# A change to a kernel

A Trainium2 kernel in Tile for eight cores. Each change is traced through the code before it is run; then its result is given, and at the end why.

## The inputs

From the reference program:

~~~python
D_MODEL = 1024
BATCH = 1
SEQ = 1024
DEPTH = 1
N_MIXERS = 4
GROUP_WIDTH = D_MODEL // N_MIXERS
N_HEADS = 4
HEAD_DIM = GROUP_WIDTH // N_HEADS
CHUNK = 64
CONV_WIDTH = 4
GLA_RANK = 16
GLA_TAU = 16.0
ROPE_BASE = 10000.0
N_GROUPS = 4
EXPERTS_PER_GROUP = 4
N_EXPERTS = N_GROUPS * EXPERTS_PER_GROUP
TOP_K = 2
D_EXPERT = D_MODEL // 2
ALPHA = (2 * DEPTH) ** 0.25
BETA = (8 * DEPTH) ** -0.25
LN_EPS = 1e-5
NORM_EPS = 1e-6
W = GROUP_WIDTH
IN_SPLITS = (W, W, W, W, W, W, W, W, N_HEADS, N_HEADS, W, W, W, W, GLA_RANK, W, W, W, W)
IN_DIM = 16 * W + 2 * N_HEADS + GLA_RANK
kernel_name = "hybrid_parallel_mixer_moe_block"
_first_inputs = setup_float32
_narrow_inputs = setup_float32
~~~

The reference program's inputs, by name, type and shape, before any split over the cores:

~~~text
x: bfloat16 [1, 1024, 1024]
c: bfloat16 [1, 1024]
ada_w: bfloat16 [1, 1024, 6144]
ada_b: bfloat16 [1, 6144]
w_in: bfloat16 [1, 1024, 4120]
mlstm_conv: bfloat16 [1, 4, 512]
mlstm_gate_b: bfloat16 [1, 8]
gla_w2: bfloat16 [1, 16, 256]
gla_b2: bfloat16 [1, 256]
hgrn_lb: bfloat16 [1, 256]
ret_norm: bfloat16 [1, 256]
mlstm_norm: bfloat16 [1, 256]
gla_norm: bfloat16 [1, 256]
hgrn_norm: bfloat16 [1, 256]
w_out: bfloat16 [1, 1024, 1024]
ln1_g: bfloat16 [1, 1024]
ln1_b: bfloat16 [1, 1024]
router_w: bfloat16 [1024, 16]
router_b: bfloat16 [16]
exp_w1: bfloat16 [1, 16, 1024, 512]
exp_w3: bfloat16 [1, 16, 1024, 512]
exp_w2: bfloat16 [1, 16, 512, 1024]
ln2_g: bfloat16 [1, 1024]
ln2_b: bfloat16 [1, 1024]
~~~

## The kernel

This version passes the check below. Parts that the changes do not touch are left out, as marked.

~~~python
import numpy as np
import ml_dtypes
import concourse.bass as bass
from concourse import mybir
from concourse.kernels.custom_comms.mesh import tile_mesh_allgather_device, tile_mesh_alltoall_device, tile_mesh_einops_device
BF = mybir.dt.bfloat16
F32 = mybir.dt.float32
U16 = mybir.dt.uint16
OP = mybir.AluOpType
AF = mybir.ActivationFunctionType
AX = mybir.AxisListType
G8 = [list(range(8))]
# ... lines 13 to 30 left out
def _tables():
# ... lines 32 to 37 left out
    t["maskb"] = np.tile(m, (1, 4))
# ... lines 39 to 65 left out
    cs = []
# ... lines 67 to 108 left out
    pk = {}
# ... lines 110 to 118 left out
def kernel(tc, ins, outs):
# ... lines 120 to 124 left out
    V, S, P, T = nc.vector, nc.scalar, nc.gpsimd, nc.tensor
    tb = {k: nc.inline_tensor(v, name="tb_" + k) for k, v in _tables().items()}
    def act(o, i, f, bias=None, scale=None):
        kw = {}
        if bias is not None:
            kw["bias"] = bias
        if scale is not None:
            kw["scale"] = scale
        return S.activation(o, i, f, **kw)
    def mm(o, l, r, start, stop, sk=False):
        return T.matmul(o, l, r, start=start, stop=stop, skip_group_check=sk)
    def after(a, b):
        tc.add_manual_dep(a.ins, b.ins.name, mybir.DependencyInfo(mybir.DependencyClass.NoSync, mybir.DependencyReason.DATA), reason="engine order")
    def tables(name, *prev):
        t = S.preload_act_table_set(name)
# ... lines 140 to 162 left out
    with top:
        cst = top.enter_context(tc.sbuf_pool(name="cst", bufs=1))
        ps = top.enter_context(tc.psum_pool(name="ps", bufs=1))
        def pst(name, shape=(128, 512), dt=F32, tag="ps", bufs=4):
            return ps.tile(list(shape), dt, name=name, tag=tag, bufs=bufs)
# ... lines 168 to 171 left out
        ident = cst.tile([128, 128], BF, name="ident")
        modc = cst.tile([128, 48], F32, name="modc")
        WO = cst.tile([128, 8, 1024], BF, name="WO", tag="WO", bufs=1)
# ... lines 175 to 179 left out
        yR = [cst.tile([128, 8, 64], BF, name="yR%d" % a) for a in range(2)]
        with tc.sbuf_pool(name="mx", bufs=1) as mx:
            c8 = load("c8", (8, 128), BF, ins["c"][0].rearrange("(k p) -> k p", k=8), pool=mx)
            nc.sync.dma_start(out=ident[:], in_=tb["ident"][:, :])
# ... lines 184 to 193 left out
            cwt = mx.tile([128, 4], BF, name="cwt")
# ... lines 195 to 200 left out
            gbt = mx.tile([96, 1], BF, name="gbt")
            nc.gpsimd.dma_start(out=gbt[32:33, :], in_=ins["mlstm_gate_b"][0:1, bass.ds(head, 1)])
            nc.gpsimd.dma_start(out=gbt[64:65, :], in_=ins["mlstm_gate_b"][0:1, bass.ds(head + 4, 1)])
            colb = mx.tile([128, 4], BF, name="colb")
            nc.gpsimd.dma_start(out=colb[0:64, 0:1], in_=ins["gla_b2"][:, :].rearrange("o p -> p o"))
            for m_ in range(2):
                nc.gpsimd.dma_start(out=cwt[64 * m_:64 * m_ + 64, :],
# ... lines 208 to 210 left out
            z8 = mx.tile([128, 32], F32, name="z8")
            V.memset(z8[:], 1.0)
            V.memset(z8[:].rearrange("p (c t) -> p c t", t=8)[:, :, 0:1], 0.0)
# ... lines 214 to 216 left out
            one1 = cst.tile([1, 128], BF, name="one1")
            V.memset(one1[:], 1.0)
            nones = cst.tile([1, 128], F32, name="nones")
            V.memset(nones[:], -1.0)
            onef = cst.tile([1, 1], F32, name="onef")
            V.memset(onef[:], 1.0)
            zrow = cst.tile([1, 512], BF, name="zrow")
            V.memset(zrow[:], 0.0)
# ... lines 225 to 228 left out
            ones64 = mx.tile([128, 64], BF, name="ones64")
            V.memset(ones64[:], 1.0)
# ... lines 231 to 234 left out
            mex = mx.tile([128, 8], F32, name="mex")
            V.memset(mex[:], 0.0)
            sx = mx.tile([128, 2, 72], BF, name="sx")
            V.memset(sx[:], 0.0)
            PBs = [mx.tile([128, 512], BF, name="PB%d" % q, tag="PB%d" % q, bufs=1) for q in range(2)]
            for q in range(2):
                P.memset(PBs[q][:], 0.0)
            V, S, T, P = ordered(V), ordered(S), ordered(T), ordered(P)
            th = mx.tile([8, 128], F32, name="th")
            act(th[:], c8[:], AF.Tanh, scale=0.5)
# ... lines 245 to 249 left out
            pc = pst("pc", (128, 8), BF, tag="pf", bufs=1)
            T.transpose(pc[:], cdb[:], ident[0:8, 0:8])
            condT = mx.tile([128, 8], BF, name="condT")
            V.tensor_copy(condT[:], pc[:])
            pm = pst("pm", (128, 6), F32, tag="acc", bufs=1)
# ... lines 255 to 257 left out
            mm(pm[:], adb[:], ident[0:6, 0:6], False, True, True)
            mod6 = mx.tile([128, 6], F32, name="mod6")
            V.tensor_copy(mod6[:], pm[:])
            tile_mesh_allgather_device(tc, modc[:].rearrange("p (r j) -> p r j", r=8), mod6[:], "R p f -> S p R f", replica_groups=G8)
            V.memset(wi[0:1, 0, 10:12, 0:1], 0.0)
            OFF = [0, 256, 1024, 1280, 512, 1536, 768, 1792, 2056, 3096, 2312, 3352, 2568, 3608, 2824, 3864]
            lnr = cst.tile([8, 4, 128], BF, name="lnr")
# ... lines 265 to 268 left out
            for sl in (10, 11, 8, 9, 4, 5, 12, 13, 0, 1, 2, 3, 6, 7, 14, 15):
                nc.sync.dma_start(out=wi[:, :, sl, :], in_=win[:, :, bass.ds(head * 64 + OFF[sl], 64)])
                if sl == 9:
                    nc.sync.dma_start(out=sel[:], in_=tb["sel"][:, :, :])
                if sl == 13:
                    nc.sync.dma_start(out=cb[:], in_=tb["cb"][:, :])
                    nc.sync.dma_start(out=rk[:], in_=tb["rk"][bass.ds(pid, 1)].rearrange("o p f -> p (o f)"))
            cs = rk[:].rearrange("p (a f) -> p a f", a=2)
            perm, blk, cenm, tri = (cb[:, 128 * i_:128 * i_ + 128] for i_ in range(4))
            alid = cb[:, 512:768].rearrange("p (a f) -> p a f", a=2)
            maskb = cb[:, 768:1280].bitcast(U16)
            cau = cb[:, 1280:1408]
# ... lines 281 to 286 left out
            for a, n in enumerate(("ln1_g", "ln1_b", "ln2_g", "ln2_b")):
                nc.sync.dma_start(out=lnr[:, a, :], in_=ins[n][0].rearrange("(k c) -> k c", k=8))
            wov = ins["w_out"][0].rearrange("(m h d) c -> m d h c", m=4, h=4)
            for m_ in range(4):
                nc.sync.dma_start(out=WO[:].rearrange("p (h a) c -> p h a c", a=2)[64 * (m_ % 2):64 * (m_ % 2) + 64, :, m_ // 2, :], in_=wov[m_])
# ... lines 292 to 303 left out
            def warm(n, src, cols=512, tag="oA"):
                pw = pst("pw", tag=tag, bufs=1)
                for _ in range(n):
                    mm(pw[:, 0:cols], ident[:], src, True, True)
            warm(8, ada[:, 0, 0:512])
            pt = [pst("pt%d" % q, (128, 2, 512), BF) for q in range(4)]
            for k in range(8):
                for n in range(4):
                    T.transpose(pt[k // 2][:, k % 2, 128 * n:128 * n + 128], xs[:, n, 128 * k:128 * k + 128], ident[:])
            pth = pst("pth", (128, 8, 4), BF, tag="pf", bufs=1)
            for k in range(8):
                T.transpose(pth[:, k, 0:3], xh[0:3, 128 * k:128 * k + 128], ident[0:3, 0:3])
            warm(4, ada[:, 0, 0:512])
            identf = cst.tile([128, 128], F32, name="identf")
            V.tensor_copy(identf[:], ident[:])
            cols = mx.tile([128, 4], F32, name="cols")
            V.tensor_copy(cols[0:64, 0:1], colb[0:64, 0:1])
            sc1p = mx.tile([128, 8], F32, name="sc1p")
            V.tensor_scalar(sc1p[:], modc[:, 8:16], 1.0, None, OP.add)
            hT = mx.tile([128, 8, 512], BF, name="hT")
            KO = [0, 4, 1, 2, 5, 3, 6, 7]
            for k in KO:
                src = pt[k // 2][:, k % 2, :]
                if k in (4, 5):
                    act(hT[:, k, :], src, AF.Identity, bias=modc[:, k:k + 1], scale=sc1p[:, k:k + 1])
                else:
                    V.tensor_scalar(hT[:, k, :], src, sc1p[:, k:k + 1], modc[:, k:k + 1], OP.mult, OP.add)
            hh = mx.tile([128, 8, 3], F32, name="hh")
            V.tensor_tensor(hh[:], pth[:, :, 0:3], sc1p[:].unsqueeze(2).to_broadcast([128, 8, 3]), OP.mult)
            V.tensor_tensor(hh[:], hh[:], modc[:, 0:8].unsqueeze(2).to_broadcast([128, 8, 3]), OP.add)
            hhb = mx.tile([128, 8, 3], BF, name="hhb")
            V.tensor_scalar(hhb[:], hh[:], per[:, 0:1], None, OP.mult)
            def proj(name, s0, **kw):
                p_ = pst(name, **kw)
                for i_, k in enumerate(KO):
# ... lines 339 to 365 stand in the diff
                pb = pst("pb", tag="pf", bufs=1)
                for q in range(4):
                    mm(pb[:, 128 * q:128 * q + 128], sel[:, 3 + 4 * hf + q, :], lnf[:, a_, :], True, True, True)
                return lambda: act(dst[:, 512 * hf:512 * hf + 512], pb[:], AF.Copy)
            pz = pst("pz", (64, 512))
            mm(pz[:], gw2[:], lrb[:], True, True)
            kB = mx.tile([128, 512], F32, name="kB")
            Z = mx.tile([128, 512], F32, name="Z", tag="tA")
            V.tensor_copy(Z[64:128, :], pKB[64:128, :])
            act(Z[0:64, :], pz[:], AF.Identity, bias=cols[0:64, 0:1])
            za = mx.tile([128, 512], F32, name="za", tag="tB")
            act(za[:], Z[:], AF.Abs)
            act(za[:], za[:], AF.Exp, scale=-1.0)
# ... lines 379 to 391 stand in the diff
                pv = pst("pv", (128, 2, 128))
                for i_, k in enumerate(KO):
                    mm(pv[:], hT[:, k, 128 * J:128 * J + 128], wi[:, k].rearrange("p (a s) f -> p a (s f)", a=2)[:, :, 256:384], i_ == 0, i_ == 7)
                pvs.append(pv)
# ... lines 396 to 414 stand in the diff
            G3 = Gc[:].rearrange("p (c t) -> p c t", t=16)
            E2 = mx.tile([128, 512], F32, name="E2", tag="tB")
            V.tensor_tensor(E2[:].rearrange("p (c t) -> p c t", t=16), G3[:, :, 15:16].to_broadcast([128, 32, 16]), G3, OP.subtract)
            ge = mx.tile([128, 32], F32, name="ge")
            V.tensor_copy(ge[:], G3[:, :, 15:16].rearrange("p c t -> p (c t)"))
            E1 = mx.tile([128, 512], F32, name="E1", tag="tA")
            V.tensor_tensor(E1[:].rearrange("p (c t) -> p c t", t=16), G3, G3[:, :, 7:8].to_broadcast([128, 32, 16]), OP.subtract)
            act(E2[:], E2[:], AF.Exp)
            ac = mx.tile([128, 32], F32, name="ac")
            act(ac[:], ge[:], AF.Exp)
# ... lines 425 to 448 stand in the diff
            def vb(J):
                for q in range(2):
                    P.tensor_tensor(VB[:, J, q], Vt[:, J, 2 + q, :].unsqueeze(2).to_broadcast([128, 64, 8]),
                                    vbm[:].unsqueeze(1).to_broadcast([128, 64, 8]), OP.mult)
# ... lines 453 to 526 stand in the diff
            for k in range(4):
# ... lines 528 to 563 stand in the diff
            act(Mb[:], pMb[:], AF.Copy)
# ... lines 565 to 601 stand in the diff
                sl = slice(128 * J, 512)
                prs[J] = pst("pr")
                mm(prs[J][:, 0:n], KA[0:64, 128 * J:128 * J + 128], QA[0:64, sl], True, True)
                pms[J] = pst("pm_")
                mm(pms[J][:, 0:n], KA[64:128, 128 * J:128 * J + 128], QA[64:128, sl], True, True)
            def weightA(J):
                n = 512 - 128 * J
                ee = ees[J] = mx.tile([128, 512], F32, name="ag", bufs=2)
                V.scalar_tensor_tensor(ee[:, 0:128], Mb[:, 128 * J:128 * J + 128], acol[:, J:J + 1], cm, OP.add, OP.min)
# ... lines 611 to 684 stand in the diff
            dd = mx.tile([128, 512], F32, name="dd", tag="tmp", bufs=2)
            act(dd[64:128, :], dn[64:128, :], AF.Abs)
# ... lines 687 to 692 stand in the diff
            mm(pvb[:], blk[:], sqb[:], True, True)
            rsb = mx.tile([128, 512], F32, name="rsb", tag="tmp", bufs=2)
            act(rsb[:], pvb[:], AF.Ln, bias=epsn[:])
            act(rsb[:], rsb[:], AF.Exp, scale=-0.5)
            oAs = mx.tile([128, 512], BF, name="oAs", tag="Pr", bufs=2)
            V.tensor_copy(oAs[0:64, :], oA[0:64, :])
# ... lines 699 to 728 stand in the diff
            V, S, P, T = nc.vector, nc.scalar, nc.gpsimd, nc.tensor
        with tc.sbuf_pool(name="tk", bufs=1, reuse_waits="tile") as tk:
            rr = [pst("po0"), pst("po1")]
            for hf in range(2):
                hs_ = slice(512 * hf, 512 * hf + 512)
                for a_ in range(2):
                    mm(rr[hf][:], alid[:, a_, :], xres[:, hs_], a_ == 0, False)
            for hf, kk in [(hf, 2 * h_ + a_) for a_ in (1, 0) for hf in range(2) for h_ in range(4)]:
                    h_, a_ = kk // 2, kk % 2
                    lastw = mm(rr[hf][:], yR[a_][:, 2 * h_:2 * h_ + 2, :], WO[:, kk, 512 * hf:512 * hf + 512], False, kk == 6)
            ln1r = tk.tile([128, 2, 1024], BF, name="ln1r")
            for a, n in enumerate(("ln1_g", "ln1_b")):
                nc.sync.dma_start(out=ln1r[:, a, :], in_=ins[n][0].partition_broadcast(128))
            for a in range(2):
                after(act(ln1r[:, a, :], ln1r[:, a, :], AF.Copy, scale=ALPHA), lasty)
            plc = pst("plc", (128, 2, 8), BF, tag="pf", bufs=1)
            for a in range(2):
                T.transpose(plc[:, a, :], lnr[:, a, :], ident[0:8, 0:8])
            hA = cst.tile([128, 8], F32, name="hA")
            hC = cst.tile([128, 8], F32, name="hC")
            s2p = cst.tile([128, 8], F32, name="s2p")
            c_ = V.tensor_scalar(s2p[:], modc[:, 32:40], 1.0, None, OP.add)
            after(c_, lasty)
            V.tensor_tensor(hA[:], plc[:, 0, :], s2p[:], OP.mult)
            V.tensor_tensor(hC[:], plc[:, 1, :], s2p[:], OP.mult)
# ... lines 754 to 759 left out
            V.tensor_tensor(RWs[:], RWf[:], hA[:].unsqueeze(2).to_broadcast([128, 8, 16]), OP.mult)
            prb = pst("prb", (1, 16), tag="pf", bufs=1)
# ... lines 762 to 766 left out
            for hf in range(2):
                V.bn_stats(st[:, hf, :], rr[hf][:])
# ... lines 769 to 771 left out
            act(rs_[:], mv[:, 1:2], AF.Ln, bias=epsl[:])
            act(rs_[:], rs_[:], AF.Exp, scale=-0.5)
# ... lines 774 to 776 left out
            V.tensor_scalar(xn[:, 0:512], rr[0][:], mv[:, 0:1], rs_[:], OP.subtract, OP.mult)
            act(xn[:, 512:1024], rr[1][:], AF.Identity, bias=nmr[:], scale=rs_[:])
            hx = tk.tile([128, 8, 128], BF, name="hx")
            for q in range(2):
                px = pst("px", (128, 4, 128), BF)
                for k in range(4):
                    T.transpose(px[:, k, :], xn[:, 128 * (4 * q + k):128 * (4 * q + k) + 128], ident[:])
                o_ = hx[:, 4 * q:4 * q + 4, :]
                if q:
                    act(o_, px[:], AF.Copy)
# ... lines 787 to 790 left out
            tile_mesh_allgather_device(tc, xg[:, :], xn[:], "R p f -> S (R p) f", replica_groups=G8)
            P.tensor_tensor(x1[:], xn[:], ln1r[:, 0, :], OP.mult)
            P.tensor_tensor(x1[:], x1[:], ln1r[:, 1, :], OP.add)
# ... lines 794 to 802 left out
            sil_ = tables("silu_and_others", S.activation(pe[:], plg[:], AF.Exp, bias=mxl[:], accum_out=sm[:]))
# ... lines 804 to 816 left out
            V.tensor_tensor(t1[:].unsqueeze(2), hi[:, :, 0:1], hi[:, :, 1:2], OP.max)
            V.tensor_tensor(u1[:].unsqueeze(2), hi[:, :, 0:1], hi[:, :, 1:2], OP.min)
            V.tensor_tensor(u2[:].unsqueeze(2), lo[:, :, 0:1], lo[:, :, 1:2], OP.max)
# ... lines 820 to 829 left out
            V.tensor_tensor(ing[:], eq[:, 1:5], eq[:, 0:4], OP.subtract)
            wm = tk.tile([128, 4, 4], F32, name="wm")
            V.tensor_tensor(wm[:], sl_[:], u1[:].unsqueeze(2).to_broadcast([128, 4, 4]), OP.is_ge)
            V.tensor_tensor(wm[:], wm[:], ing[:].unsqueeze(2).to_broadcast([128, 4, 4]), OP.mult)
# ... lines 834 to 842 left out
            tile_mesh_allgather_device(tc, gall[:], gt[:], "R p f -> S p R f", replica_groups=G8, stream="ag")
# ... lines 844 to 847 left out
            for r in range(8):
                mm(pp[:, r + 1:9, :], onesb[:], fl[:, r:r + 1, :].to_broadcast([128, 8 - r, 4]), False, r == 7, True)
# ... lines 850 to 857 left out
            V.tensor_tensor(base[:], ends[:], ntf[:], OP.subtract)
            V.tensor_scalar(base[:], base[:], 128.0, None, OP.mult)
            pos3 = tk.tile([128, 8, 4], F32, name="pos3")
            V.tensor_tensor(pos3[:], pp[:, 0:8, :], base[:].unsqueeze(1).to_broadcast([128, 8, 4]), OP.add)
# ... lines 862 to 876 left out
            for nb in (2, 1):
                LT[nb] = cst.tile([128, 2, nb, 128], BF, name="LT%d" % nb)
                for c in range(nb):
                    pln = pst("pln", (128, 2, 128), tag="pf", bufs=1)
                    after(mm(pln[:], sel[:, si_, :], lnf[:, 2:4, :], True, True), lastw)
                    after(act(LT[nb][:, :, c, :], pln[:], AF.Copy), sil_)
                    si_ += 1
            tile_mesh_allgather_device(tc, x1g[:, :], x1[:], "R p f -> S (R p) f", replica_groups=G8)
            V, S, T, P = ordered(V), ordered(S), ordered(T), ordered(P)
# ... lines 886 to 891 left out
            pw = pst("pw", tag="oA", bufs=1)
            def slots(j0, j1, warm=0):
                n = j1 - j0
                OH = OHs[j0]
                pgt = pst("pgt", (128, 5, 24), tag="acc", bufs=1)
                for j in range(j0, j1):
                    for r in range(8):
                        mm(pgt[:, j - j0, :], OH[:, r, 128 * (j - j0):128 * (j - j0) + 128], gall[:, r, :], r == 0, r == 7, True)
                        if warm and j == j0:
                            mm(pw[:, 0:warm], ident[:], W2[:, 0, 0:warm], True, True)
                gs_ = tk.tile([128, 5, 24], F32, name="gs_", bufs=2)
                V.tensor_copy(gs_[:, 0:n, :], pgt[:, 0:n, :])
                V.tensor_tensor(oi[:, 0, j0:j1].unsqueeze(2), gs_[:, 0:n, 23:24], gs_[:, 0:n, 21:22], OP.add)
                for j in range(j0, j1):
                    P.indirect_dma_start(out=hg[:, j, :], out_offset=None, in_=xg[:, :],
# ... lines 907 to 912 left out
                V.tensor_tensor(oi[:, 1, j0:j1].unsqueeze(2), ot[:, 0:n, 0:1], ot[:, 0:n, 1:2], OP.add)
            xrs = {}
            own_ = tk.tile([128, 128], BF, name="own_")
            S.copy(own_[:].rearrange("p (q x) -> p q x", x=8), ident[:, bass.ds(pid * 16, 16)].unsqueeze(2).to_broadcast([128, 16, 8]))
            def own_rows(c0, c1):
                j0, j1 = BAT[c0][0], BAT[c1 - 1][1]
                nj, n = j1 - j0, c1 - c0
                po_ = pst("po_", (128, NT, 2), tag="acc", bufs=1)
# ... lines 921 to 924 left out
                V.tensor_tensor(ow5[:, 0:n, 0:nj], fc[:, 395:461].rearrange("p (b j) -> p b j", b=6)[:, c0:c1, j0:j1], ow[:, 0:nj].unsqueeze(1).to_broadcast([128, n, nj]), OP.mult)
# ... lines 926 to 999 left out
            def open_(b):
                cc.append(tail.enter_context(tc.collective(replica_groups=G8, sems=9, stream="tail", shared_outs=[by8(o_) for b_, o_ in oals.items() if b_] + [za[:]])))
            def send(sem, o_, i_, **kw):
                inc = cc[0].remote_dma_broadcast_einops(o_, i_, remote_sem=cc[0].sems[sem], **kw)
# ... lines 1004 to 1009 left out
                    tile_mesh_einops_device(tc, flat(zs[b][:]), by8(ysbs[b][:]), reduce="R (S p) f m -> S (p f) m", op=OP.add, sizes={"S": 8, "p": 16, "f": 8}, replica_groups=G8, stream=b)
                else:
                    send(b + 3, zs[b], by8(ysbs[b][:]), rearrange="R (S p) f m -> S (p f) R m", sizes={"S": 8, "p": 16, "f": 8})
            def norm2(b):
# ... lines 1014 to 1017 left out
                r2 = tk.tile([128, nb, 128], F32, name="r2", tag="r2%d" % nb, bufs=2)
# ... lines 1019 to 1075 left out
            def gather_(b):
                kw = dict(repeat="R (q f) m -> S (R q) f m", sizes={"q": 16, "f": 8})
# ... lines 1078 to 1143 left out
~~~

## The check

Each version is built for the chip and then run in the instruction-level simulator with its race detector on. The run must end, and the outputs must be finite and agree with the reference within bounds. A version can fail by a data race, a semaphore race, a deadlock, NaN or inf, wrong values, a read of memory that it has not written, or a refusal by the build. The simulator fills memory that was never written with NaN and refuses most reads of bytes that still belong to an earlier tile. Tile gives a tile its slot at its first write; tiles of one tag take their slots in the order in which the code first writes them, while other ready work may be reordered; a deadlock over slots is found when the kernel is built.

## Change 1, to the kernel above

~~~diff
--- before.py
+++ after.py
@@ -339,27 +339,27 @@
                     mm(p_[:], wi[:, k, s0:s0 + 2, :], hT[:, k, :], i_ == 0, i_ == 7)
                 return p_
             lnf = cst.tile([8, 6, 128], BF, name="lnf")
+            gb = mx.tile([96, 1], F32, name="gb")
+            V.tensor_copy(gb[32:33, :], gbt[32:33, :])
+            V.tensor_copy(gb[64:65, :], gbt[64:65, :])
+            cwf = mx.tile([128, 4], F32, name="cwf")
+            dgs = mx.tile([128, 4, 128], BF, name="dgs")
+            V.tensor_copy(cwf[:], cwt[:])
+            for k in range(4):
+                V.tensor_scalar(dgs[:, k, :], ident[:], cwf[:, k:k + 1], None, OP.mult)
             plr = pst("plr", (96, 512))
             for i_, k in enumerate(KO):
                 mm(plr[:], wl[:, k, :], hT[:, k, :], i_ == 0, i_ == 7)
+            lrb = mx.tile([16, 512], BF, name="lrb")
+            V.tensor_copy(lrb[:], plr[0:16, :])
+            irow = mx.tile([1, 512], F32, name="irow")
+            frow = mx.tile([1, 512], F32, name="frow")
+            act(frow[:], plr[64:65, :], AF.Identity, bias=gb[64:65, :])
+            act(irow[:], plr[32:33, :], AF.Identity, bias=gb[32:33, :])
+            pKB = proj("pKB", 10)
             pg2 = pst("pg2", (8, 2, 128), tag="pf", bufs=1)
             for a_ in range(2):
                 T.transpose(pg2[:, a_, :], modc[:, (40, 16)[a_]:(48, 24)[a_]], identf[:])
-            V.tensor_copy(lnf[:, 4:6, :], pg2[:])
-            gb = mx.tile([96, 1], F32, name="gb")
-            V.tensor_copy(gb[32:33, :], gbt[32:33, :])
-            V.tensor_copy(gb[64:65, :], gbt[64:65, :])
-            irow = mx.tile([1, 512], F32, name="irow")
-            frow = mx.tile([1, 512], F32, name="frow")
-            act(frow[:], plr[64:65, :], AF.Identity, bias=gb[64:65, :])
-            lrb = mx.tile([16, 512], BF, name="lrb")
-            V.tensor_copy(lrb[:], plr[0:16, :])
-            act(irow[:], plr[32:33, :], AF.Identity, bias=gb[32:33, :])
-            fa = mx.tile([1, 512], F32, name="fa")
-            act(fa[:], frow[:], AF.Abs)
-            act(fa[:], fa[:], AF.Exp, scale=-1.0)
-            act(fa[:], fa[:], AF.Ln, bias=onef[0:1, :])
-            pKB = proj("pKB", 10)
             g1r = cst.tile([128, 1024], BF, name="g1r")
             g2r = cst.tile([128, 1024], BF, name="g2r")
             def grow(dst, a_, hf):
@@ -379,13 +379,13 @@
             zl = za
             act(zl[:], za[:], AF.Ln, bias=1.0)
             V.tensor_copy(kB[0:64, :], pKB[0:64, :])
-            lfr = fa
-            V.scalar_tensor_tensor(lfr[:], frow[:], 0.0, fa[:], OP.min, OP.subtract)
-            Brow = frow
-            V.tensor_tensor_scan(Brow[:], one1[0:1, 0:1].to_broadcast([1, 512]), lfr[:], 0.0, OP.mult, OP.add)
+            V.tensor_copy(lnf[:, 4:6, :], pg2[:])
+            fa = mx.tile([1, 512], F32, name="fa")
+            act(fa[:], frow[:], AF.Abs)
+            act(fa[:], fa[:], AF.Exp, scale=-1.0)
+            act(fa[:], fa[:], AF.Ln, bias=onef[0:1, :])
             pQB = proj("pQB", 8)
-            g_ = grow(g1r, 5, 0)
-            g_()
+            grow(g1r, 5, 0)()
             Vt = mx.tile([128, 4, 4, 64], BF, name="Vt")
             pvs = []
             def values(J):
@@ -396,19 +396,14 @@
             def vcopy(J):
                 act(Vt[:, J, :, :].rearrange("p (a b) f -> p a (b f)", a=2), pvs[J][:], AF.Copy)
             values(0)
+            values(1)
             vcopy(0)
-            values(1)
-            vcopy(1)
-            g_ = grow(g1r, 5, 1)
-            tq = mx.tile([128, 512], F32, name="tq", tag="tmp", bufs=2)
-            act(tq[64:128, :], pQB[64:128, :], AF.Tanh, scale=0.5)
             lf = mx.tile([128, 512], F32, name="lf", tag="tC")
             V.scalar_tensor_tensor(lf[:], Z[:], 0.0, zl[:], OP.min, OP.subtract)
             ka = mx.tile([128, 512], F32, name="ka", tag="tmp", bufs=2)
             V.tensor_tensor(ka[64:128, :], lf[64:128, :], Z[64:128, :], OP.subtract)
             act(kB[64:128, :], ka[64:128, :], AF.Exp)
-            qB = mx.tile([128, 512], F32, name="qB")
-            act(qB[0:64, :], pQB[0:64, :], AF.Copy)
+            vcopy(1)
             V.tensor_scalar(lf[:], lf[:], per[:, 2:3], -10.0, OP.mult, OP.max)
             Gc = mx.tile([128, 512], F32, name="Gc")
             V.tensor_tensor_scan(Gc[:], rmask[:], lf[:], 0.0, OP.mult, OP.add)
@@ -425,24 +420,19 @@
             exqp = mx.tile([128, 512], F32, name="exqp", tag="tC")
             act(exqp[:], E1[:], AF.Exp, bias=per[:, 1:2])
             values(2)
-            vcopy(2)
             values(3)
-            g_()
-            vcopy(3)
-            arow = irow
-            V.tensor_tensor(arow[:], irow[:], Brow[:], OP.subtract)
-            az = mx.tile([128, 32], F32, name="az")
-            V.tensor_tensor(az[:], ac[:], z8[:], OP.mult)
+            g_ = grow(g1r, 5, 1)
             gcum = mx.tile([128, 32], F32, name="gcum")
             V.tensor_tensor_scan(gcum[:], rmask[:, 1:2].to_broadcast([128, 32]), ge[:], 0.0, OP.mult, OP.add)
             V.tensor_tensor(gcum[:], gcum[:], ge[:], OP.subtract)
+            az = mx.tile([128, 32], F32, name="az")
+            V.tensor_tensor(az[:], ac[:], z8[:], OP.mult)
             Kt = mx.tile([128, 512], BF, name="Kt")
             V.tensor_tensor(Kt[:], kB[:], E2[:], OP.mult)
-            M0 = mx.tile([1, 512], F32, name="M0", tag="M0")
-            V.tensor_tensor_scan(M0[:], arow[:], arow[:], -1e30, OP.max, OP.max)
-            V.scalar_tensor_tensor(mex[0:1, 0:1], M0[:, 511:512], 0.0, Brow[:, 511:512], OP.max, OP.add)
-            mrc = mx.tile([128, 8, 8], F32, name="mrc")
-            tile_mesh_allgather_device(tc, mrc[:], mex[:], "R p f -> S p R f", replica_groups=G8)
+            lfr = fa
+            V.scalar_tensor_tensor(lfr[:], frow[:], 0.0, fa[:], OP.min, OP.subtract)
+            Brow = frow
+            V.tensor_tensor_scan(Brow[:], one1[0:1, 0:1].to_broadcast([1, 512]), lfr[:], 0.0, OP.mult, OP.add)
             vbm = mx.tile([128, 8], BF, name="vbm")
             P.tensor_copy(vbm[:], maskb[:, 15:128:16])
             VB = mx.tile([128, 4, 2, 64, 8], BF, name="VB", tag="ada")
@@ -453,74 +443,81 @@
             vb(0)
             vb(1)
             pR = proj("pR", 0)
-            rb_ = mx.tile([128, 512], BF, name="rb_", tag="Pm", bufs=2)
-            act(rb_[:], pR[:], AF.Copy)
-            V.scalar_tensor_tensor(qB[64:128, :], tq[64:128, :], 1.0, pQB[64:128, :], OP.add, OP.mult)
-            Qp = mx.tile([128, 512], BF, name="Qp")
-            V.tensor_tensor(Qp[:], qB[:], exqp[:], OP.mult)
-            Sts, pus = [], []
-            def states(J):
-                pk = pst("pkB", (128, 128), BF)
-                T.transpose(pk[:], Kt[:, 128 * J:128 * J + 128], ident[:])
-                Kw = mx.tile([128, 128], BF, name="KwB", bufs=2)
-                act(Kw[:], pk[:], AF.Copy)
+            pkB = pst("pkB", (128, 4, 128), BF, tag="oA", bufs=1)
+            for J in range(4):
+                T.transpose(pkB[:, J, :], Kt[:, 128 * J:128 * J + 128], ident[:])
+            KwB = mx.tile([128, 4, 128], BF, name="KwB")
+            act(KwB[:], pkB[:], AF.Copy)
+            Sts, azbs, pus = [], [], []
+            def decays(J):
                 azb = mx.tile([128, 64, 8], F32, name="azb", tag="azb", bufs=2)
                 act(azb[:], az[:, 8 * J:8 * J + 8].unsqueeze(1).to_broadcast([128, 64, 8]), AF.Copy)
+                azbs.append(azb)
+            def states(J):
                 pu = pst("pu", (128, 64, 8))
                 for q in range(2):
-                    mm(pu[64 * q:64 * q + 64, :, :], Kw[:, 64 * q:64 * q + 64], VB[:, J, q], True, True, True)
-                pus.append((pu, azb))
+                    mm(pu[64 * q:64 * q + 64, :, :], KwB[:, J, 64 * q:64 * q + 64], VB[:, J, q], True, True, True)
+                pus.append(pu)
             def scan(J):
-                pu, azb = pus[J]
+                pu = pus[J]
                 St = mx.tile([128, 64, 8], BF, name="St", bufs=4)
                 if J:
                     V.scalar_tensor_tensor(pu[:, :, 0:1], Sts[-1][:, :, 7:8], ac[:, 8 * J:8 * J + 1], pu[:, :, 0:1], OP.mult, OP.add)
-                V.tensor_tensor_scan(St[:].rearrange("p v c -> p (v c)"), azb[:].rearrange("p v c -> p (v c)"), pu[:].rearrange("p v c -> p (v c)"), 0.0, OP.mult, OP.add)
+                V.tensor_tensor_scan(St[:].rearrange("p v c -> p (v c)"), azbs[J][:].rearrange("p v c -> p (v c)"), pu[:].rearrange("p v c -> p (v c)"), 0.0, OP.mult, OP.add)
                 Sts.append(St)
-            states(0)
+            decays(0)
             act(E1[:], E1[:], AF.Exp, scale=-1.0)
+            vcopy(2)
+            vb(2)
             act(Gc[:], Gc[:], AF.Exp, bias=per[:, 1:2])
             dcs = mx.tile([128, 32], F32, name="dcs")
             act(dcs[:], gcum[:], AF.Exp)
+            vcopy(3)
+            vb(3)
+            rb_ = mx.tile([128, 512], BF, name="rb_", tag="Pm", bufs=2)
+            act(rb_[:], pR[:], AF.Copy)
+            g_()
+            states(0)
             scan(0)
+            tq = mx.tile([128, 512], F32, name="tq", tag="tmp", bufs=2)
+            act(tq[64:128, :], pQB[64:128, :], AF.Tanh, scale=0.5)
+            decays(1)
+            qB = mx.tile([128, 512], F32, name="qB")
+            act(qB[0:64, :], pQB[0:64, :], AF.Copy)
+            pM = proj("pM", 2, tag="oB", bufs=1)
+            states(1)
+            arow = irow
+            V.tensor_tensor(arow[:], irow[:], Brow[:], OP.subtract)
+            M0 = mx.tile([1, 512], F32, name="M0", tag="M0")
+            V.tensor_tensor_scan(M0[:], arow[:], arow[:], -1e30, OP.max, OP.max)
+            V.scalar_tensor_tensor(mex[0:1, 0:1], M0[:, 511:512], 0.0, Brow[:, 511:512], OP.max, OP.add)
+            mrc = mx.tile([128, 8, 8], F32, name="mrc")
+            tile_mesh_allgather_device(tc, mrc[:], mex[:], "R p f -> S p R f", replica_groups=G8)
             Kp = mx.tile([128, 512], BF, name="Kp")
             V.tensor_tensor(Kp[:], kB[:], E1[:], OP.mult)
-            Qt = mx.tile([128, 512], BF, name="Qt")
-            P.tensor_tensor(Qt[:], qB[:], Gc[:], OP.mult)
-            vb(2)
-            prr = pst("prr", tag="pf", bufs=1)
+            prr = pst("prr")
             mm(prr[:], perm[:], rb_[:], True, True)
-            pM = proj("pM", 2, tag="acc", bufs=1)
             pMh = pst("pMh", (128, 3), tag="oA", bufs=1)
             for k in range(8):
                 mm(pMh[:], wi[:, k, 2:4, :], hhb[:, k, :], k == 0, k == 7)
             xe = mx.tile([128, 515], BF, name="xe")
             act(xe[:, 0:3], pMh[:], AF.Copy)
             act(xe[:, 3:515], pM[:], AF.Copy)
-            states(1)
-            r1 = mx.tile([128, 512], BF, name="r1", tag="Pr", bufs=2)
-            V.tensor_tensor(r1[:], rb_[:], cs[:, 0, :], OP.mult)
-            r2 = mx.tile([128, 512], BF, name="r2", tag="Pr", bufs=2)
-            V.tensor_tensor(r2[:], prr[:], cs[:, 1, :], OP.mult)
             scan(1)
-            cwf = mx.tile([128, 4], F32, name="cwf")
-            dgs = mx.tile([128, 4, 128], BF, name="dgs")
-            V.tensor_copy(cwf[:], cwt[:])
-            for k in range(4):
-                V.tensor_scalar(dgs[:, k, :], ident[:], cwf[:, k:k + 1], None, OP.mult)
-            QA = mx.tile([128, 512], BF, name="QA")
-            KA = mx.tile([128, 512], BF, name="KA")
-            V.tensor_tensor(QA[0:64, :], r1[0:64, :], r2[0:64, :], OP.add)
-            V.tensor_tensor(KA[0:64, :], r1[64:128, :], r2[64:128, :], OP.add)
-            mkv = maskb[:]
-            def inside(q, **kw):
-                pq = pst("pq", **kw)
-                for J in range(4):
-                    bl = slice(128 * J, 128 * J + 128)
-                    mm(pq[:, bl], Kp[64 * q:64 * q + 64, bl], Qp[64 * q:64 * q + 64, bl], True, True, True)
-                V.copy_predicated(PBs[q][:], mkv, pq[:])
-            inside(0, tag="oA", bufs=1)
-            pac = pst("pac", (128, 4))
+            V.scalar_tensor_tensor(qB[64:128, :], tq[64:128, :], 1.0, pQB[64:128, :], OP.add, OP.mult)
+            Qp = mx.tile([128, 512], BF, name="Qp")
+            V.tensor_tensor(Qp[:], qB[:], exqp[:], OP.mult)
+            Qt = mx.tile([128, 512], BF, name="Qt")
+            P.tensor_tensor(Qt[:], qB[:], Gc[:], OP.mult)
+            Qi = mx.tile([128, 512], BF, name="Qi")
+            P.tensor_tensor(Qi[:].rearrange("p (c t) -> p c t", t=16), Qt[:].rearrange("p (c t) -> p c t", t=16),
+                            dcs[:].unsqueeze(2).to_broadcast([128, 32, 16]), OP.mult)
+            for kk in range(8):
+                P.tensor_tensor(WO[:, kk, :], WO[:, kk, :], g1r[:], OP.mult)
+            states(2)
+            decays(2)
+            pGA = proj("pGA", 6, tag="pf", bufs=1)
+            pac = pst("pac", (128, 4), tag="oA", bufs=1)
             for J in range(4):
                 mm(pac[:, J:J + 1], arow[:, 128 * J:128 * J + 128], onef[:], True, True, True)
             pcv = pst("pcv", tag="acc", bufs=1)
@@ -528,36 +525,56 @@
                 mm(pcv[:], dgs[:, k, :], xe[:, k:k + 512], k == 0, k == 3)
             tcv = mx.tile([128, 512], F32, name="tcv", tag="tmp", bufs=2)
             act(tcv[:], pcv[:], AF.Tanh, scale=0.5)
-            states(2)
-            vb(3)
-            Qi = mx.tile([128, 512], BF, name="Qi")
-            P.tensor_tensor(Qi[:].rearrange("p (c t) -> p c t", t=16), Qt[:].rearrange("p (c t) -> p c t", t=16),
-                            dcs[:].unsqueeze(2).to_broadcast([128, 32, 16]), OP.mult)
+            states(3)
             scan(2)
-            V.scalar_tensor_tensor(QA[64:128, :], tcv[0:64, :], 1.0, pcv[0:64, :], OP.add, OP.mult)
+            decays(3)
+            tga = mx.tile([128, 512], F32, name="tga", tag="tga")
+            act(tga[:], pGA[:], AF.Tanh, scale=0.5)
+            gA = mx.tile([128, 512], BF, name="gA")
+            act(gA[0:64, :], pGA[0:64, :], AF.Copy)
+            r1 = mx.tile([128, 512], BF, name="r1", tag="Pr", bufs=2)
+            V.tensor_tensor(r1[:], rb_[:], cs[:, 0, :], OP.mult)
+            r2 = mx.tile([128, 512], BF, name="r2", tag="Pr", bufs=2)
+            V.tensor_tensor(r2[:], prr[:], cs[:, 1, :], OP.mult)
+            QA = mx.tile([128, 512], BF, name="QA")
+            KA = mx.tile([128, 512], BF, name="KA")
+            V.tensor_tensor(QA[0:64, :], r1[0:64, :], r2[0:64, :], OP.add)
+            V.tensor_tensor(KA[0:64, :], r1[64:128, :], r2[64:128, :], OP.add)
             V.scalar_tensor_tensor(KA[64:128, :], tcv[64:128, :], 1.0, pcv[64:128, :], OP.add, OP.mult)
-            pGA = proj("pGA", 6, tag="pf", bufs=1)
-            tga = mx.tile([128, 512], F32, name="tga", tag="tmp", bufs=2)
-            act(tga[:], pGA[:], AF.Tanh, scale=0.5)
-            inside(1, tag="oA", bufs=1)
-            oB = pst("oB", tag="oB", bufs=1)
-            mm(oB[:], one1[:], zrow[:], True, False, True)
-            states(3)
+            scan(3)
+            V.tensor_copy(sx[:, 1, 0:64], Sts[3][:, :, 7])
             acol = mx.tile([128, 4], F32, name="acol")
             V.tensor_copy(acol[:], pac[:])
             acl = mx.tile([128, 4], F32, name="acl")
             V.tensor_scalar(acl[:], acol[:], per[:, 3:4], None, OP.add)
-            scan(3)
-            V.tensor_copy(sx[:, 1, 0:64], Sts[3][:, :, 7])
             minr = mx.tile([1, 1], F32, name="minr")
             V.tensor_scalar(minr[:], mrc[0:1, bass.ds(head * 2, 1), 0:1].rearrange("p a b -> p (a b)"), per[0:1, 0:1], None, OP.mult)
             Mrow = M0
             V.tensor_scalar(Mrow[:], M0[:], minr[:], None, OP.max)
-            pGB = proj("pGB", 14, tag="acc", bufs=1)
-            tgb = mx.tile([128, 512], F32, name="tgb", tag="tmp", bufs=2)
+            pGB = proj("pGB", 14)
+            tgb = mx.tile([128, 512], F32, name="tgb", tag="tgb")
             act(tgb[:], pGB[:], AF.Tanh, scale=0.5)
-            gA = mx.tile([128, 512], BF, name="gA")
-            V.scalar_tensor_tensor(gA[0:64, :], tga[0:64, :], 1.0, pGA[0:64, :], OP.add, OP.mult)
+            gB = mx.tile([128, 512], BF, name="gB")
+            act(gB[0:64, :], pGB[0:64, :], AF.Copy)
+            oB = pst("oB", tag="oB", bufs=1)
+            mm(oB[:], one1[:], zrow[:], True, False, True)
+            def outSt(J):
+                for c in range(8):
+                    g = 8 * J + c + 1
+                    if g == 32:
+                        continue
+                    for q in range(2):
+                        mm(oB[64 * q:64 * q + 64, 16 * g:16 * g + 16], Sts[J][64 * q:64 * q + 64, :, c], Qt[64 * q:64 * q + 64, 16 * g:16 * g + 16], False, False, True)
+            def inside(q, **kw):
+                pq = pst("pq", **kw)
+                for J in range(4):
+                    bl = slice(128 * J, 128 * J + 128)
+                    mm(pq[:, bl], Kp[64 * q:64 * q + 64, bl], Qp[64 * q:64 * q + 64, bl], True, True, True)
+                return pq
+            pkA = pst("pkA", (128, 4, 128), BF)
+            for J in range(4):
+                T.transpose(pkA[:, J, :], KA[:, 128 * J:128 * J + 128], ident[:])
+            outSt(0)
             pMb = pst("pMb", tag="oA", bufs=1)
             mm(pMb[:], nones[:], Mrow[:], True, True)
             Mb = mx.tile([128, 512], F32, name="Mb")
@@ -565,37 +582,25 @@
             wjt = mx.tile([128, 4, 2], F32, name="wjt")
             V.tensor_copy(wjt[:, :, 0:1], per[:, 9:10].unsqueeze(1).to_broadcast([128, 4, 1]))
             act(wjt[:, :, 1:2], acol[:].unsqueeze(2), AF.Exp, bias=Mb[:, 511:512])
-            gB = mx.tile([128, 512], BF, name="gB")
-            V.scalar_tensor_tensor(gB[0:64, :], tgb[0:64, :], 1.0, pGB[0:64, :], OP.add, OP.mult)
+            V.scalar_tensor_tensor(QA[64:128, :], tcv[0:64, :], 1.0, pcv[0:64, :], OP.add, OP.mult)
+            mrow = fa
+            V.tensor_tensor(mrow[:], Mrow[:], Brow[:], OP.add)
+            outSt(1)
+            Kw = mx.tile([128, 4, 2, 64], BF, name="Kw")
+            V.tensor_tensor(Kw[:].rearrange("p j a f -> p (j a) f"), pkA[:].rearrange("p j (a f) -> p (j a) f", a=2),
+                            wjt[:].rearrange("p j a -> p (j a)").unsqueeze(2).to_broadcast([128, 8, 64]), OP.mult)
+            pq = [inside(0), inside(1, tag="oA", bufs=1)]
             pS = pst("pS", (128, 72), tag="pf", bufs=1)
             for J in range(4):
-                pk = pst("pk", (128, 128), BF)
-                T.transpose(pk[:], KA[:, 128 * J:128 * J + 128], ident[:])
-                Kw = mx.tile([128, 2, 64], BF, name="Kw", bufs=2)
-                V.tensor_tensor(Kw[:], pk[:].rearrange("p (a f) -> p a f", a=2), wjt[:, J, :].unsqueeze(2).to_broadcast([128, 2, 64]), OP.mult)
-                mm(pS[0:64, 0:64], Kw[:, 0, :], Vt[:, J, 0, :], J == 0, J == 3, True)
-                mm(pS[64:128, 0:64], Kw[:, 1, :], Vt[:, J, 1, :], J == 0, False, True)
-                mm(pS[64:128, 64:65], Kw[:, 1, :], ones64[:, 0:1], False, J == 3, True)
+                mm(pS[0:64, 0:64], Kw[:, J, 0, :], Vt[:, J, 0, :], J == 0, J == 3, True)
+                mm(pS[64:128, 0:64], Kw[:, J, 1, :], Vt[:, J, 1, :], J == 0, False, True)
+                mm(pS[64:128, 64:65], Kw[:, J, 1, :], ones64[:, 0:1], False, J == 3, True)
             V.tensor_copy(sx[0:64, 0, 0:64], pS[0:64, 0:64])
             V.tensor_copy(sx[64:128, 0, 0:65], pS[64:128, 0:65])
             srx = mx.tile([128, 8, 144], BF, name="srx")
             tile_mesh_allgather_device(tc, srx[:], sx[:].rearrange("p a f -> p (a f)"), "R p f -> S p R f", replica_groups=G8)
             V.memset(W13[0:1, 4, 0, 0, 0:1], 0.0)
             w13(4, 8)
-            def outsB(J):
-                bl = slice(128 * J, 128 * J + 128)
-                for q in range(2):
-                    mm(oB[64 * q:64 * q + 64, bl], Vt[:, J, 2 + q, :], PBs[q][:, bl], False, False, True)
-                for c in range(8):
-                    g = 8 * J + c
-                    if g == 0:
-                        continue
-                    St = Sts[(g - 1) // 8]
-                    for q in range(2):
-                        mm(oB[64 * q:64 * q + 64, 16 * g:16 * g + 16], St[64 * q:64 * q + 64, :, (g - 1) % 8], Qt[64 * q:64 * q + 64, 16 * g:16 * g + 16], False, False, True)
-            oA = pst("oA", tag="oA", bufs=1)
-            dn = pst("dn", tag="acc", bufs=1)
-            mrow = fa
             prs, pms, ees = {}, {}, {}
             def scoreA(J):
                 n = 512 - 128 * J
@@ -611,74 +616,82 @@
                 if J < 3:
                     act(ee[:, 128:n], Mb[:, 128 * J + 128:512], AF.Exp, bias=acl[:, J:J + 1])
                 act(ee[:, 0:128], ee[:, 0:128], AF.Exp, bias=per[:, 3:4])
+            Prs, Pms = {}, {}
+            def maskA(J):
+                n = 512 - 128 * J
+                Pr = Prs[J] = mx.tile([128, 512], BF, name="Pr", tag="Pr", bufs=2)
+                if J < 3:
+                    act(Pr[:, 128:n], prs[J][:, 128:n], AF.Copy)
+                V.tensor_tensor(Pr[:, 0:128], prs[J][:, 0:128], cau, OP.mult)
+                Pm = Pms[J] = mx.tile([128, 512], BF, name="Pm", tag="Pm", bufs=2)
+                V.tensor_tensor(Pm[:, 0:n], pms[J][:, 0:n], ees[J][:, 0:n], OP.mult)
             def outA(J):
                 n = 512 - 128 * J
                 sl = slice(128 * J, 512)
-                Pr = mx.tile([128, 512], BF, name="Pr", tag="Pr", bufs=2)
-                V.tensor_tensor(Pr[:, 0:128], prs[J][:, 0:128], cau, OP.mult)
-                if J < 3:
-                    act(Pr[:, 128:n], prs[J][:, 128:n], AF.Copy)
-                Pm = mx.tile([128, 512], BF, name="Pm", tag="Pm", bufs=2)
-                V.tensor_tensor(Pm[:, 0:n], pms[J][:, 0:n], ees[J][:, 0:n], OP.mult)
-                mm(oA[0:64, sl], Vt[:, J, 0, :], Pr[:, 0:n], J == 0, False, True)
-                mm(oA[64:128, sl], Vt[:, J, 1, :], Pm[:, 0:n], J == 0, False, True)
-                mm(dn[64:128, sl], ones64[:], Pm[:, 0:n], J == 0, False, True)
+                mm(oA[0:64, sl], Vt[:, J, 0, :], Prs[J][:, 0:n], J == 0, False, True)
+                mm(oA[64:128, sl], Vt[:, J, 1, :], Pms[J][:, 0:n], J == 0, False, True)
+                mm(dn[64:128, sl], ones64[:], Pms[J][:, 0:n], J == 0, False, True)
+            mkv = maskb[:]
+            scoreA(0)
             weightA(0)
-            scoreA(0)
-            V.tensor_tensor(mrow[:], Mrow[:], Brow[:], OP.add)
+            for q in range(2):
+                V.copy_predicated(PBs[q][:], mkv, pq[q][:])
+            weightA(1)
+            outSt(2)
+            pmb = pst("pmb", tag="pf", bufs=1)
+            mm(pmb[:], nones[:], mrow[:], True, True)
+            maskA(0)
             scoreA(1)
-            outsB(0)
-            weightA(1)
-            outA(0)
+            Fl = mx.tile([128, 512], F32, name="Fl", tag="tB")
+            act(Fl[64:128, :], pmb[64:128, :], AF.Exp)
+            outSt(3)
+            oA = pst("oA", tag="oA", bufs=1)
+            dn = pst("dn", tag="acc", bufs=1)
+            maskA(1)
+            weightA(2)
+            scoreA(2)
             pmi = pst("pmi", (128, 1), tag="pf", bufs=1)
             mm(pmi[:], nones[:], minr[:], True, True)
+            for J in range(4):
+                bl = slice(128 * J, 128 * J + 128)
+                for q in range(2):
+                    mm(oB[64 * q:64 * q + 64, bl], Vt[:, J, 2 + q, :], PBs[q][:, bl], False, False, True)
+            outA(0)
             minb = mx.tile([128, 1], F32, name="minb")
             V.scalar_tensor_tensor(minb[:], pmi[:], -1.0, per[:, 3:4], OP.mult, OP.add)
             Wq = mx.tile([128, 512], F32, name="Wq", tag="tA")
             act(Wq[64:128, :], Mb[64:128, :], AF.Exp, bias=minb[64:128, :])
-            scoreA(2)
-            outsB(1)
-            weightA(2)
+            weightA(3)
+            scoreA(3)
+            maskA(2)
             outA(1)
-            scoreA(3)
-            outsB(2)
-            pmb = pst("pmb", tag="pf", bufs=1)
-            mm(pmb[:], nones[:], mrow[:], True, True)
+            maskA(3)
+            outA(2)
             qAi = mx.tile([128, 512], BF, name="qAi")
             V.tensor_tensor(qAi[64:128, :], QA[64:128, :], Wq[64:128, :], OP.mult)
-            weightA(3)
-            outA(2)
-            outsB(3)
-            Fl = mx.tile([128, 512], F32, name="Fl", tag="tB")
-            act(Fl[64:128, :], pmb[64:128, :], AF.Exp)
             outA(3)
-            V.tensor_scalar(Fl[64:128, :], Fl[64:128, :], 2.0 ** -63, None, OP.max)
             for a, n in ((1, 0.5), (2, 0.5)):
                 V.tensor_scalar(cols[0:64, a:a + 1], colb[0:64, a:a + 1], n, None, OP.mult)
             V.tensor_copy(cols[64:128, 1:3], colb[64:128, 1:3])
             V.tensor_scalar(gB[64:128, :], tgb[64:128, :], 0.5, 0.5, OP.mult, OP.add)
-            V.tensor_scalar(gA[64:128, :], tga[64:128, :], 0.5, 0.5, OP.mult, OP.add)
             gBc = mx.tile([128, 512], BF, name="gBc")
             gAc = mx.tile([128, 512], BF, name="gAc")
-            V.tensor_scalar(gBc[0:64, :], gB[0:64, :], cols[0:64, 2:3], None, OP.mult)
-            V.tensor_scalar(gAc[0:64, :], gA[0:64, :], cols[0:64, 1:2], None, OP.mult)
             act(gBc[64:128, :], rmask[64:128, :], AF.Identity, bias=cols[64:128, 2:3], scale=0.0)
             act(gAc[64:128, :], rmask[64:128, :], AF.Identity, bias=cols[64:128, 1:2], scale=0.0)
             tables("natural_log_exp_and_others")
-            V.tensor_copy(lnf[:, 0:4, :], lnr[:])
-            for kk in range(8):
-                P.tensor_tensor(WO[:, kk, :], WO[:, kk, :], g1r[:], OP.mult)
             sin = mx.tile([128, 2, 72], BF, name="sin")
             V.tensor_scalar(sin[:].rearrange("p a f -> p (a f)"), srx[:, bass.ds(head * 2, 1), :].rearrange("p a f -> p (a f)"), per[:, 0:1], None, OP.mult)
             nrep = mx.tile([128, 64], BF, name="nrep")
             V.tensor_copy(nrep[64:128, :], sin[64:128, 0, 64:65].to_broadcast([64, 64]))
+            V.tensor_scalar(Fl[64:128, :], Fl[64:128, :], 2.0 ** -63, None, OP.max)
+            V.tensor_scalar(gA[64:128, :], tga[64:128, :], 0.5, 0.5, OP.mult, OP.add)
+            warm(6, hT[:, 0, :], tag="pf")
             for q in range(2):
                 qs = slice(64 * q, 64 * q + 64)
                 mm(oB[qs, :], sin[qs, 1, 0:64], Qi[qs, :], False, True, True)
+            mm(dn[64:128, :], nrep[64:128, :], qAi[64:128, :], False, True, True)
             mm(oA[0:64, :], sin[0:64, 0, 0:64], QA[0:64, :], False, True, True)
             mm(oA[64:128, :], sin[64:128, 0, 0:64], qAi[64:128, :], False, True, True)
-            mm(dn[64:128, :], nrep[64:128, :], qAi[64:128, :], False, True, True)
-            g_ = [grow(g2r, 4, 0)]
             oBs = mx.tile([128, 512], BF, name="oBs", tag="Pm", bufs=2)
             act(oBs[0:64, :], oB[0:64, :], AF.Copy)
             V.tensor_tensor(oBs[64:128, :], oB[64:128, :], gB[64:128, :], OP.mult)
@@ -687,6 +700,7 @@
             sqb = mx.tile([128, 512], BF, name="sqb", tag="Pm", bufs=2)
             act(sqb[:], oBs[:], AF.Square)
             V.scalar_tensor_tensor(dd[64:128, :], dd[64:128, :], 2.0 ** 63, Fl[64:128, :], OP.min, OP.max)
+            warm(4, hT[:, 0, :], tag="pf")
             act(dd[64:128, :], dd[64:128, :], AF.Ln)
             act(dd[64:128, :], dd[64:128, :], AF.Exp, scale=-1.0)
             pvb = pst("pvb")
@@ -699,30 +713,35 @@
             og = mx.tile([128, 512], F32, name="og", tag="tA")
             V.tensor_tensor(og[64:128, :], oA[64:128, :], gA[64:128, :], OP.mult)
             V.tensor_tensor(oAs[64:128, :], og[64:128, :], dd[64:128, :], OP.mult)
-            warm(6, hT[:, 0, :], tag="oA")
+            warm(4, hT[:, 0, :], tag="pf")
             pmn = pst("pmn")
             mm(pmn[:], cenm[:], oAs[:], True, True)
             sq = mx.tile([128, 512], BF, name="sq", tag="Pr", bufs=2)
             act(sq[:], pmn[:], AF.Square)
+            V.scalar_tensor_tensor(gBc[0:64, :], tgb[0:64, :], 1.0, gB[0:64, :], OP.add, OP.mult)
+            V.tensor_scalar(gBc[0:64, :], gBc[0:64, :], cols[0:64, 2:3], None, OP.mult)
             tB = mx.tile([128, 512], BF, name="tB", tag="PB1", bufs=1)
             V.tensor_tensor(tB[:], oBs[:], gBc[:], OP.mult)
             V.tensor_tensor(yT[1][:].rearrange("p s t -> p (s t)"), tB[:], rsb[:], OP.mult)
             tile_mesh_alltoall_device(tc, yR[1][:], yT[1][:], replica_groups=G8)
-            warm(2, hT[:, 0, :], tag="oA")
+            warm(2, hT[:, 0, :], tag="pf")
             pvr = pst("pvr")
             mm(pvr[:], blk[:], sq[:], True, True)
             rs = mx.tile([128, 512], F32, name="rs", tag="tmp", bufs=2)
             act(rs[:], pvr[:], AF.Ln, bias=epsn[:])
             act(rs[:], rs[:], AF.Exp, scale=-0.5)
+            V.scalar_tensor_tensor(gAc[0:64, :], tga[0:64, :], 1.0, gA[0:64, :], OP.add, OP.mult)
+            V.tensor_scalar(gAc[0:64, :], gAc[0:64, :], cols[0:64, 1:2], None, OP.mult)
             tA = mx.tile([128, 512], F32, name="tA", tag="tB")
             V.tensor_tensor(tA[:], pmn[:], gAc[:], OP.mult)
             lasty = V.tensor_tensor(yT[0][:].rearrange("p s t -> p (s t)"), tA[:], rs[:], OP.mult)
             tile_mesh_alltoall_device(tc, yR[0][:], yT[0][:], replica_groups=G8)
-            g_[0]()
-            grow(g2r, 4, 1)()
-            warm(8, hT[:, 0, :], tag="oA")
+            V.tensor_copy(lnf[:, 0:4, :], lnr[:])
+            for hf in range(2):
+                grow(g2r, 4, hf)()
+            warm(8, hT[:, 0, :], tag="pf")
             W2 = cst.tile([128, 8, 1024], BF, name="W2", tag="wiw2", bufs=1)
-            V.memset(W2[0:1, 0, 0:1], 0.0)
+            V.tensor_copy(W2[0:1, 0, 0:1], yR[0][0:1, 0, 0:1])
             nc.sync.dma_start(out=W2[:], in_=ins["exp_w2"][0].rearrange("(a b) f d -> (b f) a d", b=2))
             for q in range(4):
                 P.tensor_tensor(W2[:, 2 * q:2 * q + 2, 512:1024], W2[:, 2 * q:2 * q + 2, 512:1024], g2r[:, 512:1024].unsqueeze(1).to_broadcast([128, 2, 512]), OP.mult)
~~~

### Trace

**Step 1. Hunks.**
- 1: `gb`, `cwf`, `dgs` built before `plr`; `lrb`, `frow`, `irow` follow it; `pKB` moves before `pg2` (tag pf).
- 2: the `lnf[:, 4:6, :]` copy and the `fa` chain move after `kB[0:64]`; first `grow` runs at once.
- 3: `values(1)` before `vcopy(0)`; `tq` and `qB` move down.
- 4: `values(2)` and `values(3)` together; the `M0`/`mex`/`mrc` block moves down; second `grow` pending.
- 5: one `pkB` (tag oA) and `KwB` for four J; `decays` split from `states`; `pM` to tag oB, `prr` to ps, `pac` to oA; WO scaling moves up on GpSimd.
- 6: `tga`, `tgb` get own tags; gate halves `gA[0:64]`, `gB[0:64]` become plain copies; `pGB` to ps; `outSt`, `pkA`.
- 7: one `Kw` tile; `pq` pair; `outsB` split.
- 8: `maskA` split from `outA`; order of scores changes; `pmb` earlier.
- 9, 10: `warm` on pf; `gAc`/`gBc` finished late; `lnf[:, 0:4]` later; W2's first write reads `yR[0]`.

**Step 2. PSUM budget.** Tags are ps with 4 slots and pf, acc, oA, oB with 1 each: eight banks. `pM = proj("pM", 2, tag="oB", bufs=1)` adds no tag. `pkB` and `pkA` are 4·128·2 = 1024 bytes. No bank is over-asked.

**Step 3. ps slots, first half.** Can a first write find four live tiles whose readers stand behind it? `pt0..3` end with the `hT` loop. `plr` ends at `lrb`/`frow`/`irow`, `pKB` at `kB[0:64]`, `pz` at `Z[0:64]`. `pQB` lives until `qB[64:128]`. At `values(1)`: pQB, pv0, pv1. At `values(3)`: pQB, pv2, pv3, since `vcopy(1)` precedes. `pR` is the fourth: pQB, pv2, pv3, pR. `states(0)` then needs one; `vcopy(2)`, `vcopy(3)` and the `rb_` copy all precede it on ScalarE, and none needs `pu`. The four are exactly enough under a free pool.

**Step 4. ps slots, middle.** `states(1)`: pQB and pu1. `prr`: pQB, pu1, prr. Then `scan(1)` and `qB[64:128]` release pu1 and pQB. `states(2)`, `states(3)`: prr, pu2, pu3. `r2` and `scan(3)` precede `pGB`. `pkA` follows with `pGB` read by two ScalarE lines already. `inside(0)` joins after the `Kw` product.

**Step 5. ps slots, attention.** `scoreA(0)`: pq0, prs0, pms0. `copy_predicated` frees pq0, `maskA(0)` the pair, before `scoreA(1)`; `maskA(1)` stands before `scoreA(2)`. `scoreA(3)` stands before `maskA(2)`: prs2, pms2, prs3, pms3, four of four, with no other live. `maskA(2)` needs `ees[2]`, scores already issued and the Pr and Pm slots that `outA(0)` frees, and `outA(0)` stands before `scoreA(3)`, so nothing circles.

**Step 6. Single-slot tags.**
- pf: pc, pth, pg2, pb, pb (held until `g_()`), pGA, pS, pmb, pmi, then the pw and pb tiles of `warm` and `grow`. `g_()` precedes `pGA`; `tga` and the `gA` copy precede `pS`; sx copies precede `pmb`; `Fl` precedes `pmi`; `minb` precedes `warm`.
- oA: pw, pkB (read by `KwB`), pMh (`xe[:, 0:3]`), pac (`acol`), pMb (`Mb`), pq1 (`copy_predicated`), oA. Each reader stands before the next first write.
- acc: pm, pcv, dn. `QA[64:128]` is pcv's last reader and precedes `outA(0)`.
- oB: pM (`xe[:, 3:515]`), then oB.

So no slot cycle was found in PSUM.

**Step 7. SBUF tags with two slots.** azb: `decays(2)` needs `scan(0)`, `decays(3)` needs `scan(1)`; both stand earlier. Pr: r1, r2, Pr0, Pr1, then Pr2 in `maskA(2)` after `outA(0)`, Pr3 after `outA(1)`. Pm: rb_, Pm0, Pm1, Pm2, Pm3 likewise. ag: ee2 is first written after `maskA(0)`, ee3 after `maskA(1)`. tmp: ka, tq, tcv, dd, rsb, rs; `rs` follows the `oAs` product that ends dd. Without their own tags, tga and tgb would have had to outlive this ring; they have them.

**Step 8. Are the states summed in the right columns?** `outSt`: J=0, c=0 gives g=1 with `Sts[0][..., 0]`; J=1, c=7 gives g=16 with Sts[1] column 7; J=3, c=7 gives g=32, skipped. The old rule `(g - 1) // 8`, `(g - 1) % 8` gives the same pairs, and g=0 still has none. `oB` opens with `one1` against `zrow`, start True over all 512 columns and 128 partitions; every later matmul has start False, so PSUM adds as the Trainium skill's PSUM page states for set bits. Nothing else starts a group in that bank until release.

**Step 9. pS and packed transposes.** At J=0 the start on `pS[64:128, 0:64]` clears the bank's bits in quadrants 2 and 3, then column 64 with start False overwrites; later J add. The transposes in `pkB`/`pkA` clear bits too, but nothing accumulates there, and 128 even contiguous elements keep each pair in an aligned word.

**Step 10. Kw operands.** `pkA` viewed `p (j a) f` has steps 64 and 1, shape [128, 8, 64]; `wjt` flat is [128, 8] broadcast to 64. One PSUM tensor input, one SBUF input: within the limit of one PSUM input. `Kw[:, J, 0, :]` is [128, 64], matching `pS[0:64]`.

**Step 11. Gate values.** Before: (tga+1)·pGA, then times the column. Now `gA[0:64]` holds pGA and `gAc[0:64] = (tga+1)*gA`, then the same `cols` factor, before `tA`. `gBc` likewise before `tB`. `cols[0:64, 1:3]` is written earlier. Rows 64:128 come from `tga`/`tgb` and the ScalarE bias lines. One more bf16 rounding only. Both stt inputs start in quadrant 0.

**Step 12. Moved writers.** `lfr`/`Brow` come before `arow`; `mrow = fa` overwrites `lfr` after the Brow scan. `mkv`, `Prs`, `pq` exist before use. `vb(2)`, `vb(3)` follow their vcopies. WO needs all of `g1r`: `grow(g1r, 5, 0)()` and `g_()` precede, and WO's next reader is in the `tk` pool. `lnf[:, 5]` is copied before the first `grow`; rows 0:4 before `LT`.

**Step 13. W2 waits on `yR[0]`.** `V.tensor_copy(W2[0:1, 0, 0:1], yR[0][0:1, 0, 0:1])` is bf16, [1,1] to [1,1]. Can the wait hang? The send depends on `yT[0]`, written by `lasty`, earlier on VectorE; no printed producer of the exchange stands behind the copy on VectorE. `yR[0]` is a tracked tile, the one `rr` reads. The helper's interior is not printed.

**Step 14. Space.** tga and tgb add 2 KiB each; KwB and Kw grow by 512 bytes each: about 5 KiB. W13 and others are left out, so no total can be formed; this is the residual doubt.

**Step 15. Weighing.** No race, unwritten read or wrong index appeared in the printed lines. The riskiest new access is the VectorE read of `yR[0]`, closed by the order of `lasty`, the alltoall and the copy; next is `scoreA(3)` taking all four ps slots, closed by `maskA(1)` standing before `scoreA(2)`. The remaining risk is a build refusal for space, or a slot cycle hidden in omitted lines. The forecast is a pass.

Verdict before the run: it passes the check (chance of passing: 80 in 100).

### Result

The version passed the check.

## Why change 1 passed

A near version read memory that it had not written, or went out of bounds:

~~~text
concourse.bass_interp.WorkerFailure: Worker process crashed during simulation: 1 (exit code 1), 2 (exit code 1), 3 (exit code 1), 4 (exit code 1), 5 (exit code 1), 6 (exit code 1), 7 (exit code 1), 8 (exit code 1)
Worker 1 raised RuntimeError: Attempt to read data for sbuf tensor Vt_463 (id: 74) accessed memory that's uninitialized
(The other workers' errors are in this exception's `raised`, and on stderr.)
~~~

From that version to this one:

~~~diff
--- before.py
+++ after.py
@@ -422,4 +422,5 @@
             values(2)
             values(3)
+            g_ = grow(g1r, 5, 1)
             gcum = mx.tile([128, 32], F32, name="gcum")
             V.tensor_tensor_scan(gcum[:], rmask[:, 1:2].to_broadcast([128, 32]), ge[:], 0.0, OP.mult, OP.add)
@@ -440,6 +441,6 @@
                     P.tensor_tensor(VB[:, J, q], Vt[:, J, 2 + q, :].unsqueeze(2).to_broadcast([128, 64, 8]),
                                     vbm[:].unsqueeze(1).to_broadcast([128, 64, 8]), OP.mult)
-            for J in range(4):
-                vb(J)
+            vb(0)
+            vb(1)
             pR = proj("pR", 0)
             pkB = pst("pkB", (128, 4, 128), BF, tag="oA", bufs=1)
@@ -468,10 +469,13 @@
             act(E1[:], E1[:], AF.Exp, scale=-1.0)
             vcopy(2)
+            vb(2)
             act(Gc[:], Gc[:], AF.Exp, bias=per[:, 1:2])
             dcs = mx.tile([128, 32], F32, name="dcs")
             act(dcs[:], gcum[:], AF.Exp)
             vcopy(3)
+            vb(3)
             rb_ = mx.tile([128, 512], BF, name="rb_", tag="Pm", bufs=2)
             act(rb_[:], pR[:], AF.Copy)
+            g_()
             states(0)
             scan(0)
~~~

The place most easily broken is the GpSimd product `vb(J)`, which reads `Vt[:, J, 2 + q, :]`. Only `vcopy(J)` writes that slice. This change keeps `vb(0)` and `vb(1)` ahead of `pR`, where `vcopy(0)` and `vcopy(1)` already stand. It places `vb(2)` directly after `vcopy(2)` and `vb(3)` directly after `vcopy(3)`, both of which now come after `decays(0)`.

The deciding rule comes from the code and the message: a read traced before its writer has no write to wait for. The semaphores order a recorded write before a later read, and do not move a read behind a write that is issued afterwards.

The near version ran `for J in range(4): vb(J)` before `pR`, while `vcopy(2)` and `vcopy(3)` came after. Its message names `Vt_463` as uninitialised. The message gives no instruction; in the printed code the only reads of `Vt` that stand before their writer are those of `vb(2)`, which comes first, and `vb(3)`. The kernel before the change had both vcopies early, followed by `vb(2)` after `Qt` and `vb(3)` after `states(2)`, so the order there was safe too.

The `g_` lines of the diff add the only printed write of `g1r[:, 512:1024]`, which the `WO` product reads. Without them the near version had a second unwritten read, but it is not of `Vt` and is not the one that the message reports.

On a chip. No chip run of this version is shown, and a pass in the simulator leaves that open.

The trace in hindsight. Step 12 decided it: "`vb(2)`, `vb(3)` follow their vcopies" is the order whose absence stopped the near version. It took one clause, and step 15 ranked the `yR[0]` read and the four ps slots of `scoreA(3)` above it.

Recounted: eight PSUM banks, four live ps tiles at `scoreA(3)`, g=32 skipped in `outSt`, and growth of 2048 + 2048 + 512 + 512 = 5120 bytes, which agrees with step 14.

The build and run settle the doubts about space and about a slot cycle in omitted lines, and the wait on `yR[0]` did not hang. Steps 13 and 14 rested partly on left-out lines, as they said.

To carry over. When a per-block copy such as `vcopy(J)` is moved later, check for each J that every reader, such as `vb(J)` on another engine, still stands after its own copy in the code, since a loop over all J can read blocks that are not yet written.
